# A change to a kernel

A Trainium2 kernel in Tile. Each change is traced through the code before it is run; then its result is given, and at the end why.

## The inputs

From the reference program:

~~~python
D_MODEL = 1024
BATCH = 1
SEQ = 1024
DEPTH = 1
CHUNK = 64
N_META = 16
DN_HEADS = 8
DN_DK = 128
DN_DV = 256
DN_CONV = 4
DN_QK = DN_HEADS * DN_DK
DN_V = DN_HEADS * DN_DV
SB_HEADS = 8
SB_DH = 128
SB_W = SB_HEADS * SB_DH
SB_BLOCK = 128
D_FF = -(-8 * D_MODEL // (3 * 256)) * 256
PROJ_WIDTH = 2 * DN_QK + 2 * DN_V + 2 * DN_HEADS + 3 * SB_W + 2 * D_MODEL
RMS_EPS = 1e-6
L2_EPS = 1e-6
kernel_name = 'hybrid_gdn_stickbreak_block'
_drawn_inputs = setup_inputs
def setup_inputs(seed: int = 0) -> dict:
    key = jax.random.key(seed)
    ks = jax.random.split(key, 20)
    f32 = jnp.float32
    def nrm(k, shape, fan_in):
        return jax.random.normal(k, shape, f32) * (fan_in ** -0.5)
    def gain(k, n):
        return 1.0 + 0.02 * jax.random.normal(k, (DEPTH, n), f32)
    dt = jnp.exp(jax.random.uniform(ks[7], (DEPTH, DN_HEADS), f32) * (math.log(0.1) - math.log(1e-3)) + math.log(1e-3))
    return {
        'x': jax.random.normal(ks[0], (BATCH, SEQ, D_MODEL), f32),
        'meta_tokens': jax.random.normal(ks[1], (N_META, D_MODEL), f32),
        'norm_mix_gain': gain(ks[2], D_MODEL),
        'w_in': nrm(ks[3], (DEPTH, D_MODEL, PROJ_WIDTH), D_MODEL),
        'conv_q': nrm(ks[4], (DEPTH, DN_CONV, DN_QK), DN_CONV),
        'conv_k': nrm(ks[5], (DEPTH, DN_CONV, DN_QK), DN_CONV),
        'conv_v': nrm(ks[6], (DEPTH, DN_CONV, DN_V), DN_CONV),
        'dn_a_log': jnp.log(jax.random.uniform(ks[8], (DEPTH, DN_HEADS), f32, 1.0, 16.0)),
        'dn_dt_bias': dt + jnp.log(-jnp.expm1(-dt)),
        'dn_out_norm_gain': gain(ks[9], DN_DV),
        'sb_q_norm_gain': gain(ks[10], SB_DH),
        'sb_k_norm_gain': gain(ks[11], SB_DH),
        'w_branch_dn': nrm(ks[12], (DEPTH, DN_V, D_MODEL), DN_V),
        'w_branch_sb': nrm(ks[13], (DEPTH, SB_W, D_MODEL), SB_W),
        'w_out': nrm(ks[14], (DEPTH, D_MODEL, D_MODEL), D_MODEL),
        'norm_ffn_gain': gain(ks[15], D_MODEL),
        'w_ffn_in': nrm(ks[16], (DEPTH, D_MODEL, 2 * D_FF), D_MODEL),
        'w_ffn_out': nrm(ks[17], (DEPTH, D_FF, D_MODEL), D_FF),
    }
def setup_inputs(seed=0):
    import zlib
    import numpy as np
    out = dict(_drawn_inputs(seed))
    spreads = {}
    factors = {'norm_mix_gain': 3.92,
     'dn_out_norm_gain': 8.0,
     'sb_q_norm_gain': 24.999,
     'sb_k_norm_gain': 25.452,
     'norm_ffn_gain': 12.824}
    for name, (base, spread) in spreads.items():
        noise = np.random.default_rng([zlib.crc32(name.encode()), seed]).standard_normal(out[name].shape)
        drawn = base * np.exp(spread * noise) if base else spread * noise
        out[name] = __import__('jax').numpy.asarray(drawn.astype(out[name].dtype))
    for name, factor in factors.items():
        out[name] = (out[name] * factor).astype(out[name].dtype)
    return out
~~~

## The kernel

This version passes the check below. Parts that the changes do not touch are left out, as marked.

~~~python
from contextlib import ExitStack
import numpy as np
import concourse.bass as bass
import concourse.tile as tile
from concourse import mybir
from concourse.masks import make_identity
F32 = mybir.dt.float32
R32 = mybir.dt.float32r
AF = mybir.ActivationFunctionType
ALU = mybir.AluOpType
AX = mybir.AxisListType
P = 128
D = 1024
KT = D // P
S = 1024
NM = 16
T = S + NM
NC = S // P
H = 8
DFF = 2816
NF = DFF // P
EPS = 1e-6
NK0 = 2
HSC = float(128 ** -0.5)
CONV_CHUNKS = ((0, 348), (344, 350), (690, 350))
FULL_CHUNKS = ((0, 348), (348, 346), (694, 346))
REAL_CHUNKS = ((NM, 512), (NM + 512, 512))
START_CHUNKS = ((0, 264), (260, 392), (648, 392))
PIECES = ((0, 272), (272, 384), (656, 384))
def bc(ap, shape):
    return ap.broadcast_to(shape)
def build(tc, ctx, hT, w_mix, w_ab, w_bd, w_bs, w_o, w_fi, w_fo, small, adt, outT):
    nc = tc.nc
    PS = bass.MemoryType.PSUM
    DR = bass.MemoryType.DRAM
    cp = ctx.enter_context(tc.tile_pool(name="cp", bufs=1))
    wp = ctx.enter_context(tc.tile_pool(name="wp", bufs=2))
    slab = ctx.enter_context(tc.tile_pool(name="slab", bufs=16))
    dram = ctx.enter_context(tc.tile_pool(name="dram", bufs=1, space=DR))
    dramr = ctx.enter_context(tc.tile_pool(name="dramr", bufs=3, space=DR))
    ps_st = ExitStack()
    psp = ps_st.enter_context(tc.tile_pool(name="psp", bufs=3, space=PS))
    def pool(name, bufs, side=None):
        st = ExitStack()
        return st.enter_context(tc.tile_pool(name=name, bufs=bufs, side=side, reuse_waits="tile")), st
    def pj():
        return psp.tile([P, 512], F32, tag="pj", name="pj", bufs=3)
    def ptr():
        return psp.tile([P, 512], F32, tag="ptr", name="ptr", bufs=2)
    def pch():
        return psp.tile([P, 512], F32, tag="pch", name="pch", bufs=2)
    def pout():
        return psp.tile([P, 512], F32, tag="pout", name="pout", bufs=1)
    ident = cp.tile([P, P], F32, name="ident")
    make_identity(nc, ident)
    ones = cp.tile([P, P], F32, name="ones")
    nc.gpsimd.memset(ones, 1.0)
    nhalf = cp.tile([P, 32], F32, name="nhalf")
    nc.gpsimd.memset(nhalf, -0.5)
    def pow_nhalf(out, in_):
        n = in_.shape[-1]
        nc.gpsimd.tensor_tensor(out, in_, nhalf[: in_.shape[0], :n], op=ALU.pow)
    sm = cp.tile([P, 148], F32, name="sm")
# ... lines 64 to 70 left out
    ad = cp.tile([P, 16], F32, name="ad")
    nc.sync.dma_start(ad, adt.partition_broadcast(P))
    def load_w(src, eng=None):
        wr = wp.tile([P, KT, P], F32, name="wr")
        nc.sync.dma_start(wr, src.rearrange("p (k c) -> p k c", c=P))
        wh = wp.tile([P, KT, P], R32, name="wh")
        wl = wp.tile([P, KT, P], R32, name="wl")
        nc.scalar.copy(wh, wr)
        (eng or nc.vector).tensor_tensor(wl, wr, wh.bitcast(F32), op=ALU.subtract)
        return wh, wl
    def mm3(ps, pairs):
        n = 3 * len(pairs)
        i = 0
        for (ah, al, bh, bl) in pairs:
            for (u, v) in ((ah, bh), (ah, bl), (al, bh)):
                nc.tensor.matmul(ps, u, v, start=(i == 0), stop=(i == n - 1))
                i += 1
    def projs(tiles, src, chunks):
        xh, xl = src
        for ci, (s, n) in enumerate(chunks):
            for (wh, wl), evac, m in tiles:
                ps = pj()
                mm3(ps[:m, :n], [(wh[:, k, :m], wl[:, k, :m], xh[k][:, s:s + n], xl[k][:, s:s + n])
                                 for k in range(KT)])
                evac(ci, ps[:m, :n], s, n)
    def proj(w, src, chunks, evac):
        projs([(w, evac, P)], src, chunks)
    rows_d = dram.tile([2, 9, H, P], F32, name="rows_d")
    odn_d = dram.tile([2 * H, P, S], F32, name="odn_d")
    osb_d = dram.tile([H, P, S], F32, name="osb_d")
    zs_d = dram.tile([2 * H, P, S], F32, name="zs_d")
    kt_d = dram.tile([H, P, T], F32, name="kt_d")
    kd_d = dram.tile([H, P, NC, P], F32, name="kd_d")
    tt_d = dram.tile([H, P, S], F32, name="tt_d")
    da_d = dram.tile([H, P, S], F32, name="da_d")
    h2_d = dram.tile([KT, P, S], F32, name="h2_d")
    act_d = dram.tile([NF, P, S], F32, name="act_d")
    gate_d = dram.tile([2 * KT, P, S], F32, name="gate_d")
    xh = [slab.tile([P, T], R32, tag="s", name=f"xh{k}") for k in range(KT)]
    xl = [slab.tile([P, T], R32, tag="s", name=f"xl{k}") for k in range(KT)]
# ... lines 111 to 113 left out
    p0 = p0ctx.enter_context(tc.tile_pool(name="p0", bufs=1))
    for pi, (s, n) in enumerate(PIECES):
        hx = p0.tile([P, KT, n], F32, name=f"hx{pi}")
# ... lines 117 to 119 left out
        if pi == 0:
            war = cp.tile([P, KT, 16], F32, name="war")
            nc.sync.dma_start(war, w_ab.rearrange("p (k c) -> p k c", c=16))
            wah = cp.tile([P, KT, 16], R32, name="wah")
            nc.scalar.copy(wah, war)
            wal = cp.tile([P, KT, 16], R32, name="wal")
            nc.vector.tensor_tensor(wal, war, wah.bitcast(F32), op=ALU.subtract)
            wk0 = [load_w(w_mix[8 + h], nc.gpsimd) for h in range(NK0)]
    POOLK = (2, 5)
    def sums(pi):
# ... lines 130 to 137 left out
        sq = p0.tile([P, KT, 384], F32, name="sq")
# ... lines 139 to 145 left out
        rs = p0.tile([1, 384], F32, name="rs")
# ... lines 147 to 151 left out
        rr = p0.tile([P, 4], F32, name="rr", bufs=2)
# ... lines 153 to 165 left out
    def norm(pi, prow):
# ... lines 167 to 170 left out
        row = p0.tile([P, 384], F32, name="row")
# ... lines 172 to 187 left out
    gp, gp_st = pool("gp", 2)
    sml, sml_st = pool("sml", 1)
    beta = sml.tile([P, 9, H], F32, name="beta")
    nbe = sml.tile([P, 9, H], F32, name="nbe")
    egl = sml.tile([P, 9, H], F32, name="egl")
    rka = sml.tile([P, 9, H], F32, name="rka")
    sea = sml.tile([P, 9, H], F32, name="sea")
    ttm = sml.tile([NM, H, NM], F32, name="ttm")
    dtm = sml.tile([NM, H, NM], F32, name="dtm")
    dnc, dnc_st = pool("dnc", 1)
    p1, p1_st = pool("p1", 1)
    pk, pk_st = pool("pk", 2, "right")
    bias = pk.tile([P, 9, H, 2], F32, name="bias", bufs=1)
    ekd = pk.tile([P, 9, H], F32, name="ekd", bufs=1)
    def chain(*gens):
        for g in gens:
            yield from g
    def merge(*gens):
        gens = list(gens)
        while gens:
            for g in list(gens):
                if next(g, merge) is merge:
                    gens.remove(g)
    blk = dnc.tile([P, 8], F32, name="blk")
    nc.gpsimd.affine_select(out=blk, in_=ones[:, :8], pattern=[[-16, 8]], compare_op=ALU.is_ge,
                            fill=0.0, base=0, channel_multiplier=1)
    nc.gpsimd.affine_select(out=blk, in_=blk, pattern=[[16, 8]], compare_op=ALU.is_ge,
                            fill=0.0, base=15, channel_multiplier=-1)
    id16 = dnc.tile([P, 16], F32, name="id16")
    nc.vector.tensor_reduce(out=id16, in_=ident.rearrange("p (b i) -> p i b", i=16), axis=AX.X, op=ALU.add)
    blk2 = dnc.tile([P, 2], F32, name="blk2")
    nc.vector.tensor_reduce(out=blk2, in_=blk.rearrange("p (k two) -> p two k", two=2), axis=AX.X, op=ALU.add)
    m16 = dnc.tile([P, 32], F32, name="m16")
# ... lines 221 to 223 left out
    def gates(n):
        for _ in range(n):
            j = next(gi)
            spill_tile(72 + j, gate_d[j], False)
            yield
    def spill_tile(m, dst, silu):
        w = load_w(w_mix[m])
        def ev(ci, ps, s, n):
            gt = gp.tile([P, 512], F32, name="gt")
            nc.scalar.activation(gt, ps, AF.Sigmoid)
            if silu:
                nc.vector.tensor_tensor(gt, gt, ps, op=ALU.mult)
            nc.sync.dma_start(dst[:, ci * 512:(ci + 1) * 512], gt)
        proj(w, xn, REAL_CHUNKS, ev)
    def conv_evac(y, m):
        def ev(ci, ps, s, n):
            o = s if ci == 0 else s + 4
            e = s + n
            nc.scalar.activation(y[:, o:e], ps[:, o - s:n], AF.Copy, scale=cw[:, m, 3:4])
            for j in (2, 1, 0):
                sh = 3 - j
                oo = max(o, sh)
                nc.vector.scalar_tensor_tensor(y[:, oo:e], ps[:, oo - s - sh:n - sh], cw[:, m, j:j + 1],
                                               y[:, oo:e], op0=ALU.mult, op1=ALU.add)
            sg = gp.tile([P, 512], F32, tag="gt", name="sg")
            nc.scalar.activation(sg[:, :e - o], y[:, o:e], AF.Sigmoid)
            nc.vector.tensor_tensor(y[:, o:e], y[:, o:e], sg[:, :e - o], op=ALU.mult)
        return ev
    def conv_tile(y, m):
        proj(load_w(w_mix[m]), xn, CONV_CHUNKS, conv_evac(y, m))
    def tokview(t):
        return t.rearrange("p (n t) -> p n t", t=P)
    full = p1.tile([P, P], F32, name="full")
    nc.gpsimd.affine_select(out=full, in_=ones, pattern=[[1, P]], compare_op=ALU.is_ge,
                            fill=0.0, base=0, channel_multiplier=-1)
    suf = p1.tile([P, P], F32, name="suf")
    nc.gpsimd.affine_select(out=suf, in_=ones, pattern=[[-1, P]], compare_op=ALU.is_gt,
                            fill=0.0, base=0, channel_multiplier=1)
    loc = p1.tile([P, P], F32, name="loc")
    nc.gpsimd.tensor_copy(loc, full)
    nc.gpsimd.memset(loc[0:64, 64:128], 0.0)
    b2m = p1.tile([P, P], F32, name="b2m")
    nc.gpsimd.memset(b2m, 0.0)
    nc.gpsimd.tensor_copy(b2m[0:64, 0:64], suf[0:64, 0:64])
    nc.gpsimd.tensor_scalar(out=b2m[64:128, 64:128], in0=full[64:128, 64:128], scalar1=-1.0, scalar2=None,
                            op0=ALU.mult)
    abT = p1.tile([16, T], F32, name="abT")
    def ev_ab(ci, ps, s, n):
        nc.scalar.copy(abT[:, s:s + n], ps)
    yk0 = [pk.tile([P, T], F32, name="yk", bufs=3) for h in range(NK0)]
    projs([((wah, wal), ev_ab, 16)] + [(wk0[h], conv_evac(yk0[h], 8 + h), P) for h in range(NK0)],
          xn, START_CHUNKS)
    pab = ptr()
    for n in range(NC):
        nc.tensor.transpose(pab[:, n * 16:(n + 1) * 16], abT[:, NM + n * P:NM + (n + 1) * P], ident[:16, :16])
    nc.tensor.transpose(pab[:16, 128:144], abT[:, 0:NM], ident[:16, :16])
    ab = p1.tile([P, 9, 16], F32, name="ab")
    nc.vector.memset(ab, 0.0)
    nc.vector.tensor_copy(ab[:, 0:8, :], pab[:, 0:128].rearrange("p (n c) -> p n c", c=16))
    nc.vector.tensor_copy(ab[:16, 8, :], pab[:16, 128:144])
    sh = (P, 9, H)
    a = p1.tile([P, 9, H], F32, name="a")
    nc.vector.tensor_tensor(a, ab[:, :, 0:8], bc(ad[:, 8:16].unsqueeze(1), sh), op=ALU.add)
    nab = p1.tile([P, 9, H], F32, name="nab")
    nc.vector.scalar_tensor_tensor(nab, a, -1.0, a, op0=ALU.mult, op1=ALU.min)
    e = p1.tile([P, 9, H], F32, name="e")
    nc.scalar.activation(e, nab, AF.Exp)
    u = p1.tile([P, 9, H], F32, name="u")
    nc.vector.tensor_scalar(out=u, in0=e, scalar1=2.0, scalar2=None, op0=ALU.add)
    nc.vector.reciprocal(u, u)
    nc.vector.tensor_tensor(u, u, e, op=ALU.mult)
    u2 = p1.tile([P, 9, H], F32, name="u2")
    nc.vector.tensor_tensor(u2, u, u, op=ALU.mult)
    lnu = p1.tile([P, 9, H], F32, name="lnu")
    nc.vector.tensor_scalar(out=lnu, in0=u2, scalar1=1.0 / 19, scalar2=None, op0=ALU.mult)
    for c in (17, 15, 13, 11, 9, 7, 5, 3):
        nc.vector.scalar_tensor_tensor(lnu, lnu, 1.0 / c, u2, op0=ALU.add, op1=ALU.mult)
    nc.vector.scalar_tensor_tensor(lnu, lnu, 1.0, u, op0=ALU.add, op1=ALU.mult)
    nc.vector.tensor_scalar(out=lnu, in0=lnu, scalar1=2.0, scalar2=None, op0=ALU.mult)
    nc.vector.scalar_tensor_tensor(lnu, a, 0.0, lnu, op0=ALU.max, op1=ALU.add)
    na = p1.tile([P, 8], F32, name="na")
    nc.scalar.activation(na, ad[:, 0:8], AF.Exp)
    nc.vector.tensor_scalar(out=na, in0=na, scalar1=-1.0, scalar2=None, op0=ALU.mult)
    g = p1.tile([P, 9, H], F32, name="g")
    nc.vector.memset(g, 0.0)
    nc.vector.tensor_tensor(g[:, 0:8, :], lnu[:, 0:8, :], bc(na.unsqueeze(1), (P, 8, H)), op=ALU.mult)
    nc.vector.tensor_tensor(g[:16, 8, :], lnu[:16, 8, :], na[:16], op=ALU.mult)
    nc.scalar.activation(beta, ab[:, :, 8:16], AF.Sigmoid)
    gf = g.rearrange("p n h -> p (n h)")
    pg = ptr()
    for j, m in enumerate((loc, b2m, full, suf, ones)):
        nc.tensor.matmul(pg[:, j * 72:(j + 1) * 72], m, gf, start=True, stop=True)
    def pgv(j):
        return pg[:, j * 72:(j + 1) * 72].rearrange("p (n h) -> p n h", h=H)
    gl = p1.tile([P, 72], F32, name="gl")
    nc.vector.tensor_copy(gl, pg[:, 0:72])
    nc.vector.tensor_scalar(out=bias[:, :, :, 0], in0=pgv(0), scalar1=-1.0, scalar2=None, op0=ALU.mult)
    nc.vector.tensor_copy(bias[:, :, :, 1], pgv(1))
    eg = p1.tile([P, 9, H], F32, name="eg")
    nc.scalar.activation(eg, pgv(2), AF.Exp)
    nc.scalar.activation(ekd, pgv(3), AF.Exp)
# ... lines 325 to 329 left out
    rws = p1.tile([72, 2, P], F32, name="rws")
    nc.scalar.copy(rws, prw[:72, 0:256].rearrange("p (a b) -> p a b", b=P))
    nc.sync.dma_start(rows_d.rearrange("a n h t -> (n h) a t"), rws)
    growm = p1.tile([NM, H, NM], F32, name="growm")
    nc.sync.dma_start(growm, rows_d[0, 8, :, 0:NM].partition_broadcast(NM))
    nc.vector.tensor_tensor(growm, growm, bc(bias[:16, 8, :, 0].unsqueeze(2), (NM, H, NM)), op=ALU.add)
    nc.gpsimd.affine_select(out=growm, in_=growm, pattern=[[0, H], [1, NM]], compare_op=ALU.is_ge,
                            fill=-1e30, base=0, channel_multiplier=-1)
    nc.scalar.activation(dtm, growm, AF.Exp)
    p1_st.close()
# ... lines 340 to 342 left out
    def keys_rows(h):
        gr = pk.tile([P, NC, P], F32, name="gr")
        nc.sync.dma_start(gr, rows_d[0, 0:NC, h, :].partition_broadcast(P))
        kst[h] = {"gr": gr}
    def keys_bias(h):
        gr = kst[h]["gr"]
        g4 = gr.rearrange("p n (a b) -> p n a b", a=2)
        nc.vector.tensor_tensor(g4, g4, bc(bias[:, 0:NC, h, :].unsqueeze(3), (P, NC, 2, 64)), op=ALU.add)
        nc.gpsimd.affine_select(out=gr, in_=gr, pattern=[[0, NC], [1, P]], compare_op=ALU.is_ge,
                                fill=-1e30, base=0, channel_multiplier=-1)
    def keys_exp(h):
        gr = kst[h]["gr"]
        nc.scalar.activation(gr, gr, AF.Exp)
    def keys_tr(h):
        yk = ykt[h]
        kT = pk.tile([P, NC, P], F32, name="kT")
        so = pk.tile([P, 9], F32, name="so")
        nc.gpsimd.memset(so[:, 8:9], 0.0)
        sq = pk.tile([P, P], F32, name="sqx", bufs=1)
# ... lines 362 to 375 left out
    def keys_norm(h):
        so = kst[h]["so"]
        rk = rka[:, :, h]
        nc.gpsimd.tensor_scalar(out=rk, in0=so, scalar1=EPS, scalar2=None, op0=ALU.add)
        nc.gpsimd.tensor_tensor(rk, rk, nhalf[:, :9], op=ALU.pow)
        sr_ = pk.tile([P, 9], F32, name="rk")
        nc.gpsimd.tensor_tensor(sr_, rk, beta[:, :, h], op=ALU.mult)
        nc.gpsimd.tensor_tensor(sea[:, :, h], rk, ekd[:, :, h], op=ALU.mult)
        nc.gpsimd.tensor_tensor(nbe[:, :, h], nbe[:, :, h], rk, op=ALU.mult)
        kst[h]["s"] = sr_
    def keys_kk(h):
        yk = ykt[h]
        ks = [yk[:, NM + n * P:NM + (n + 1) * P] for n in range(NC)]
        pkk = [pch() for q in range(2)]
        for q in range(2):
            for j in range(4):
                nc.tensor.matmul(pkk[q][:, j * P:(j + 1) * P], ks[4 * q + j], ks[4 * q + j], start=True, stop=True)
        pm = pout()
        nc.tensor.matmul(pm[:16, 0:16], yk[:, 0:NM], yk[:, 0:NM], start=True, stop=True)
        kst[h].update(pkk=pkk, pm=pm)
    def keys_row(h):
        prk = ptr()
        nc.tensor.transpose(prk[:9, :P], kst[h]["s"], ident)
        rkr = pk.tile([9, P], F32, name="rkr")
        nc.scalar.copy(rkr, prk[:9, :P])
        rkd = dramr.tile([T], F32, name="rkd")
        nc.sync.dma_start(rkd[0:NM].unsqueeze(0), rkr[8:9, 0:NM])
        nc.sync.dma_start(rkd[NM:T].rearrange("(n t) -> n t", t=P), rkr[0:8, :])
        kst[h]["rkd"] = rkd
    def keys_lt(h):
        k = kst[h]
        gr = k["gr"]
        nc.vector.tensor_tensor(gr, gr, bc(rka[:, 0:NC, h].unsqueeze(2), (P, NC, P)), op=ALU.mult)
        lt = ap_.tile([P, NC, P], F32, name="lt", bufs=3)
# ... lines 410 to 412 left out
        cmpd = pk.tile([P, 9, 16], F32, name="cmpd")
# ... lines 414 to 417 left out
    def keys_rowx(h):
        k = kst[h]
        nc.sync.dma_start(da_d[h], k["gr"].rearrange("p n t -> p (n t)"))
        rowx = pk.tile([P, T], F32, name="rowx", bufs=1)
        nc.sync.dma_start(rowx, k["rkd"].partition_broadcast(P))
        k["rowx"] = rowx
    def keys_kd(h):
        kT = kst[h]["kT"]
        nc.vector.tensor_tensor(kT, kT, bc(sea[:, 0:NC, h].unsqueeze(2), (P, NC, P)), op=ALU.mult)
    def keys_kd_store(h):
        nc.sync.dma_start(kd_d[h], kst[h]["kT"])
    def keys_scale(h):
        k = kst[h]
        lt, cmpd, rowx = k["lt"], k["cmpd"], k["rowx"]
        nc.vector.tensor_tensor(lt, lt, tokview(rowx[:, NM:]), op=ALU.mult)
        nc.vector.tensor_tensor(cmpd[:16, 8, :], cmpd[:16, 8, :], rowx[:16, 0:16], op=ALU.mult)
        tmp = pk.tile([P, NC, 8, 16], F32, name="tmp", bufs=1)
        nc.vector.tensor_tensor(tmp, lt.rearrange("p n (b i) -> p n b i", i=16),
                                bc(blk.unsqueeze(1).unsqueeze(3), (P, NC, 8, 16)), op=ALU.mult)
        k["tmp"] = tmp
    def keys_diag(h):
        k = kst[h]
        nc.vector.tensor_reduce(out=k["cmpd"][:, 0:NC, :], in_=k["tmp"].rearrange("p n b i -> p n i b"),
                                axis=AX.X, op=ALU.add)
    def keys_diag_store(h):
        ld = dramr.tile([8, 16 * 144], F32, name="ld")
        nc.sync.dma_start(ld.rearrange("b (j f) -> (b j) f", j=16), kst[h]["cmpd"].rearrange("p n i -> p (n i)"))
        kst[h]["ld"] = ld
    def keys_diag_load(h):
        lrep = ap_.tile([P, 16, 9, 16], F32, name="lrep")
        for b in range(8):
            nc.sync.dma_start(lrep[b * 16:(b + 1) * 16].rearrange("p j n i -> p (j n i)"),
                              kst[h]["ld"][b].partition_broadcast(16))
        kst[h]["lrep"] = lrep
    def keys_c(h, part):
        k = kst[h]
        lrep = k["lrep"]
        if part == 0:
            X = k["X"] = ap_.tile([P, 9, 16], F32, name="X")
            nc.vector.tensor_copy(X, bc(id16.unsqueeze(1), (P, 9, 16)))
        X = k["X"]
        for j in ((0, 1, 2, 3, 4, 5), (6, 7, 8, 9, 10, 11, 12, 13, 14))[part]:
            w = 15 - j
            pr = ap_.tile([P, 9, 16], F32, name="pr", bufs=1)
# ... lines 462 to 467 left out
        t32 = ap_.tile([P, NC, 32], F32, name="t32")
# ... lines 469 to 472 left out
    tmf = [ap_.tile([P, NC, P], F32, name=f"tmf{i}", bufs=1) for i in range(2)]
    ttu = [ap_.tile([P, NC, 64], F32, name=f"ttu{i}", bufs=1) for i in range(2)]
    for t_ in (*tmf, *ttu):
        nc.gpsimd.memset(t_, 0.0)
    BL = [slice(32 * b, 32 * b + 32) for b in range(4)]
    lo, up = slice(0, 64), slice(64, P)
    def keys_c2(h):
        lt, t32 = kst[h]["lt"], kst[h]["t32"]
        tm, tu = tmf[h % 2], ttu[h % 2]
        def ps32(t, n):
            return t[:, 32 * n:32 * n + 32]
        def vw(t, w=32):
            return t.rearrange("p (n t) -> p n t", t=w)
# ... lines 486 to 489 left out
        m32 = ap_.tile([P, NC, 32], F32, name="m32")
# ... lines 491 to 496 left out
        xm = ap_.tile([P, NC, 32], F32, name="xm")
# ... lines 498 to 513 left out
        x32 = ap_.tile([P, NC, 32], F32, name="x32")
# ... lines 515 to 535 left out
        x64 = ap_.tile([P, NC, 64], F32, name="x64")
# ... lines 537 to 545 left out
    def dn_conv(h, js):
        for j in js:
            if (h, j) not in ycv:
                ycv[h, j] = cv.tile([P, T], F32, name=f"y{j}")
                conv_tile(ycv[h, j], h if j == 0 else 16 + 2 * h + j - 1)
    dst_ = {}
    dpp = {}
    def dn_prep(h):
        de = dpp[h % 2]
        kt = de.tile([P, T], F32, name="kt", bufs=1)
        nc.sync.dma_start(kt, kt_d[h])
        tm = dq.tile([P, NC, P], F32, name="tm")
        nc.sync.dma_start(tm.rearrange("p n t -> p (n t)"), tt_d[h])
        da = dq.tile([P, NC, P], F32, name="da")
        nc.sync.dma_start(da.rearrange("p n t -> p (n t)"), da_d[h])
        er = dq.tile([P, NC, P], F32, name="er")
# ... lines 562 to 567 left out
        sqq = dq.tile([P, S], F32, name="sqx")
# ... lines 569 to 572 left out
        cq = de.tile([P, 8], F32, name="cq", bufs=1)
# ... lines 574 to 576 left out
        cq2 = de.tile([P, 8], F32, name="cq2", bufs=1)
        nc.gpsimd.tensor_tensor(cq2, cq, cq, op=ALU.mult)
        qd = de.tile([P, NC, P], F32, name="qd", bufs=1)
        nc.gpsimd.tensor_tensor(qd, tokview(yq[:, NM:]), er, op=ALU.mult)
        ka = dq.tile([P, NC, 2, P], F32, name="ka")
        mt = de.tile([P, NC, 2, P], F32, name="mt", bufs=1)
# ... lines 583 to 604 left out
        kdm = dp.tile([NM, P], F32, name="kdm", bufs=1)
        nc.vector.tensor_scalar(out=kdm, in0=pm[:16, 0:128], scalar1=sea[:16, 8, h:h + 1], scalar2=None,
                                op0=ALU.mult)
        vbm = dp.tile([NM, 256], F32, name="vbm", bufs=1)
# ... lines 609 to 615 left out
        Sst = dp.tile([P, 256], F32, name="S", bufs=3)
        nc.vector.tensor_copy(Sst, ps0[:, 0:256])
        vb = dp.tile([P, NC, 256], F32, name="vb")
# ... lines 619 to 628 left out
    def dn_scan(h):
        ks, Sst, vb, qd, mt, cq, cq2 = dst_.pop(h)
        for hf in range(2):
            osb = dp.tile([P, 4, 256], F32, name="osb")
            so = dp.tile([P, 4], F32, name="so")
            for j in range(4):
# ... lines 635 to 637 left out
                rt = dp.tile([P, 256], F32, name="rt")
                nc.vector.scalar_tensor_tensor(rt, pks[:, 0:256], nbe[:, n, h:h + 1], vb[:, n, :],
                                               op0=ALU.mult, op1=ALU.add)
                if n < NC - 1:
                    pds = pch()
                    nc.tensor.matmul(pds[:, 0:256], mt[:, n, 0, :], rt, start=True, stop=True)
                    S2 = dp.tile([P, 256], F32, name="S", bufs=3)
                    nc.vector.scalar_tensor_tensor(S2, Sst, egl[:, n, h:h + 1], pds[:, 0:256],
                                                   op0=ALU.mult, op1=ALU.add)
                po = pout()
                nc.tensor.matmul(po[:, 0:256], qd[:, n, :], Sst, start=True, stop=False)
                nc.tensor.matmul(po[:, 0:256], mt[:, n, 1, :], rt, start=False, stop=True)
                if n < NC - 1:
                    Sst = S2
                nc.scalar.activation(osb[:, j, :], po[:, 0:256], AF.Square, accum_out=so[:, j:j + 1])
                nc.scalar.copy(osb[:, j, :], po[:, 0:256])
                yield
            f = dp.tile([P, 4], F32, name="f")
            nc.gpsimd.tensor_tensor(f, so, cq2[:, hf * 4:hf * 4 + 4], op=ALU.mult)
            nc.gpsimd.tensor_scalar(out=f, in0=f, scalar1=1.0 / 256, scalar2=EPS, op0=ALU.mult, op1=ALU.add)
            pow_nhalf(f, f)
            nc.gpsimd.tensor_tensor(f, f, cq[:, hf * 4:hf * 4 + 4], op=ALU.mult)
            for j in range(4):
                nc.vector.tensor_scalar(out=osb[:, j, :], in0=osb[:, j, :], scalar1=f[:, j:j + 1], scalar2=None,
                                        op0=ALU.mult)
            yield
            for v in range(2):
                zt = dp.tile([P, 512], F32, name="zt")
                nc.sync.dma_start(zt, zs_d[2 * h + v, :, hf * 512:(hf + 1) * 512])
                pot = ptr()
                for j in range(4):
                    nc.tensor.transpose(pot[:, j * P:(j + 1) * P], osb[:, j, v * P:(v + 1) * P], ident)
                nc.vector.scalar_tensor_tensor(zt, pot, dng[:, v:v + 1], zt, op0=ALU.mult, op1=ALU.mult)
                nc.sync.dma_start(odn_d[2 * h + v, :, hf * 512:(hf + 1) * 512], zt)
            yield
    ykt = dict(enumerate(yk0))
    def spill_evac(dst, silu):
        def ev(ci, ps, s, n):
            gt = gp.tile([P, 512], F32, name="gt")
            nc.scalar.activation(gt, ps, AF.Sigmoid)
            if silu:
                nc.vector.tensor_tensor(gt, gt, ps, op=ALU.mult)
            nc.sync.dma_start(dst[:, ci * 512:(ci + 1) * 512], gt)
        return ev
    def key_tile(h):
        ykt[h] = pk.tile([P, T], F32, name="yk", bufs=3)
        return conv_evac(ykt[h], 8 + h)
    def dn_tile(j):
        ycv[0, j] = cv.tile([P, T], F32, name=f"y{j}")
        return conv_evac(ycv[0, j], 0 if j == 0 else 16 + j - 1)
    fill = [(32 + j, REAL_CHUNKS, lambda j=j: spill_evac(zs_d[j], True)) for j in range(2 * H)]
    fill += [(72 + j, REAL_CHUNKS, lambda j=j: spill_evac(gate_d[j], False)) for j in (next(gi) for _ in range(8))]
    keyt = [(8 + h, CONV_CHUNKS, lambda h=h: key_tile(h)) for h in range(NK0, H)]
    dnt = [(0 if j == 0 else 16 + j - 1, CONV_CHUNKS, lambda j=j: dn_tile(j)) for j in range(3)]
    seq = fill[:7]
    for h, kt_ in enumerate(keyt):
        seq += [kt_] + fill[7 + 2 * h:9 + 2 * h]
    seq += fill[19:22] + dnt + fill[22:]
    due = {}
    def at(slot, fn, *args):
        due.setdefault(max(slot, 0), []).append((fn, args))
    c2s = {}
    def c2_step(h):
        if h not in c2s:
            c2s[h] = keys_c2(h)
        next(c2s[h], None)
    for h in range(H):
        b = 7 * h
        late_ = 3 * (h == 0)
        at(b - 4, keys_rows, h)
        at(b + 1 + late_, keys_bias, h)
        at(b + 2 + late_, keys_exp, h)
        at(b + 4, keys_tr, h)
        at(b + 5, keys_norm, h)
        at(b + 5, keys_kk, h)
        at(b + 6, keys_row, h)
        at(b + 6, keys_lt, h)
        at(b + 7, keys_rowx, h)
        at(b + 7, keys_kd, h)
        at(b + 8, keys_kd_store, h)
        at(b + 10, keys_scale, h)
        at(b + 11, keys_diag, h)
        at(b + 12, keys_diag_store, h)
        at(b + 13, keys_diag_load, h)
        at(b + 15, keys_c, h, 0)
        at(b + 16, keys_c, h, 1)
        for i in range(7):
            at(b + 17 + i, c2_step, h)
        at(b + 25, c2_step, h)
    PE_STEPS = (keys_tr, keys_kk, keys_row, c2_step)
    wraw, wsp = {}, {}
    def w_raw(i):
        if i < len(seq):
            wraw[i] = wp.tile([P, KT, P], F32, name="wr")
            nc.sync.dma_start(wraw[i], w_mix[seq[i][0]].rearrange("p (k c) -> p k c", c=P))
    def w_cast(i):
        if i < len(seq):
            wr = wraw.pop(i)
            wh = wp.tile([P, KT, P], R32, name="wh")
            wl = wp.tile([P, KT, P], R32, name="wl")
            nc.scalar.copy(wh, wr)
            nc.vector.tensor_tensor(wl, wr, wh.bitcast(F32), op=ALU.subtract)
            wsp[i] = wh, wl
    ET = mybir.EngineType
    w_raw(0)
    w_raw(1)
    w_cast(0)
    slot = 0
    with tc.manual_schedule(engines={ET.PE, ET.DVE, ET.Activation, ET.Pool, ET.SP}):
        for i, (m, chunks, mk) in enumerate(seq):
            ev = mk()
            wh, wl = wsp.pop(i)
            for ci, (s, n) in enumerate(chunks):
                ps = pj()
                mm3(ps[:, :n], [(wh[:, k], wl[:, k], xh[k][:, s:s + n], xl[k][:, s:s + n]) for k in range(KT)])
                if ci == 0:
                    w_raw(i + 2)
                steps = due.pop(slot, [])
                for fn, args in sorted(steps, key=lambda x: x[0] in PE_STEPS):
                    fn(*args)
                ev(ci, ps[:, :n], s, n)
                if ci == 0:
                    w_cast(i + 1)
                slot += 1
        for k in sorted(due):
            for fn, args in due[k]:
                fn(*args)
    pk_st.close()
    dpp[0], dpe_st = pool("dpe", 1, "right")
    dq, dq_st = pool("dq", 1, "right")
    first = dn_prep(0)
    for _ in range(4):
        next(first)
    ap_st.close()
    dp, dp_st = pool("dp", 2)
    dpp[1] = dp
    merge(first)
    for h in range(H - 1):
        merge(dn_scan(h), dn_prep(h + 1))
    dq_st.close()
    dpe_st.close()
    sr, sr_st = pool("sr", 1, "right")
    def split_pool(dst_h, dst_l, src):
        nc.scalar.copy(dst_h, src)
        nc.vector.tensor_tensor(dst_l, src, dst_h.bitcast(F32), op=ALU.subtract)
    sst, vst = {}, {}
    def meta_tile(px, name, n):
        t = px.tile([80, n, P], R32, name=name)
        nc.gpsimd.memset(t.bitcast(F32), 0.0)
        return t
    vms = [meta_tile(sr, f"vm{i}", 1)[:, 0] for i in range(2)]
    wms = []
    def sb_prep(h):
        sx = sl_[0] if h % 2 else sr
        qh = sx.tile([P, S], R32, name="qh")
        ql = sx.tile([P, S], R32, name="ql")
        kh = sx.tile([P, T], R32, name="kh")
        kl = sx.tile([P, T], R32, name="kl")
        w = load_w(w_mix[56 + h])
        ky = sr.tile([P, T], F32, name="ky")
        sqk = sr.tile([P, T], F32, name="sqk")
        def ev_k(ci, ps, s, n):
            nc.scalar.copy(ky[:, s:s + n], ps)
            nc.scalar.activation(sqk[:, s:s + n], ps, AF.Square)
# ... lines 802 to 807 left out
        rk = sr.tile([P, 9], F32, name="rk")
        nc.vector.tensor_scalar(out=rk, in0=pn[:, 0:9], scalar1=1.0 / 128, scalar2=EPS, op0=ALU.mult, op1=ALU.add)
        pow_nhalf(rk, rk)
        yield
        w = load_w(w_mix[48 + h])
        sqq = sr.tile([P, T], F32, name="sqk")
        def ev_q(ci, ps, s, n):
            c = slice(ci * 512, (ci + 1) * 512)
            nc.scalar.activation(sqq[:, c], ps, AF.Square)
            nc.scalar.activation(qh[:, c], ps, AF.Copy, scale=sbqg)
            nc.vector.scalar_tensor_tensor(ql[:, c], ps, sbqg, qh[:, c].bitcast(F32),
                                           op0=ALU.mult, op1=ALU.subtract)
# ... lines 820 to 822 left out
        rkr = gp.tile([P, 512], F32, tag="gt", name="rkr")[:9, :P]
        nc.scalar.copy(rkr, prk[:9, :P])
        rkd = dramr.tile([T], F32, name="rkd")
        nc.sync.dma_start(rkd[0:NM].unsqueeze(0), rkr[8:9, 0:NM])
        nc.sync.dma_start(rkd[NM:T].rearrange("(n t) -> n t", t=P), rkr[0:8, :])
        rkrow = sr.tile([P, T], F32, name="rkrow")
# ... lines 829 to 834 left out
        cq = sx.tile([P, 8], F32, name="cq")
# ... lines 836 to 838 left out
        ncq = sx.tile([P, 8], F32, name="ncq")
# ... lines 840 to 842 left out
        if h % 2 == 0:
            ws = []
            for k0 in (0, 4):
                wr = wp.tile([P, KT, P], F32, name="wr")
                for j in range(2):
                    nc.sync.dma_start(wr[:, j::2], w_mix[64 + h + j, :, k0 * P:(k0 + 4) * P]
                                      .rearrange("p (k c) -> p k c", c=P))
                wh = wp.tile([P, KT, P], R32, name="wh")
                wl = wp.tile([P, KT, P], R32, name="wl")
# ... lines 852 to 854 left out
            for j in range(2):
                px = sl_[0] if j and h % 4 else sr
                vs.append([px.tile([P, NC, P], R32, name=f"v{x}{j}") for x in "hl"] + [vms[(h // 2 % 2 + 1) * j]])
# ... lines 858 to 877 left out
    def sb_att(h):
# ... lines 879 to 881 left out
        for pr in range(NC // 2):
            nb = 2 * pr + 2
            wth = sl.tile([P, NC, 2, P], R32, name="wth")
            wtl = sl.tile([P, NC, 2, P], R32, name="wtl")
            wm = wms[pr % 2]
            for half in range(2):
                i = 2 * pr + half
                K = NM + P * (i + 1)
                nch = -(-K // 512)
                step = (-(-K // nch) + 1) // 2 * 2
                spt = sl.tile([P, T], F32, name="spt", bufs=3)
                kpt = sl.tile([P, T + 2], F32, name="kpt", bufs=2)
# ... lines 894 to 901 left out
                nc.gpsimd.affine_select(out=spt[:, dg], in_=spt[:, dg], pattern=[[-1, P]], compare_op=ALU.is_gt,
                                        fill=0.0, base=0, channel_multiplier=1)
                nc.gpsimd.affine_select(out=kpt[:, dg], in_=kpt[:, dg], pattern=[[-1, P]], compare_op=ALU.is_gt,
                                        fill=1.0, base=0, channel_multiplier=1)
                nc.gpsimd.memset(kpt[:, K:K + 1], 1.0)
                nc.vector.tensor_tensor_scan(out=kpt[:, 0:K][:, ::-1], data0=kpt[:, 0:K][:, ::-1],
# ... lines 908 to 931 left out
            ot = sl.tile([P, 256], F32, name="ot", bufs=2)
# ... lines 933 to 948 left out
    Q = ("11", "12", "21", "22")
    HS = (slice(0, 512), slice(512, 1024))
    def quad(q):
        return 4 * (q[0] == "2"), HS[q[1] == "2"]
    def sub(out, a, b, eng=None):
        (eng or nc.vector).tensor_tensor(out, a, b, op=ALU.subtract)
    def add(out, a, b, eng=None):
        (eng or nc.vector).tensor_tensor(out, a, b, op=ALU.add)
    def mul(out, a, b, eng=None):
        (eng or nc.vector).tensor_tensor(out, a, b, op=ALU.mult)
    def v4(t):
        return t.rearrange("p (a b) -> p a b", a=2)
    def ent(ts, k):
        return ts[k // 2][:, k % 2]
    def sblock(pool_, name):
        w_ = T if pool_ is slab else S
        return [[v4(pool_.tile([P, w_], R32, tag="s", name=f"{name}{i}{j}")[:, :1024]) for j in range(2)]
                for i in range(2)]
    def split2(b, i, src, eng=None):
        n = src.shape[1]
        hi, lo_ = b[i]
        nc.scalar.copy(hi[:, :n], src)
        sub(lo_[:, :n], src, hi[:, :n].bitcast(F32), eng)
    def split_of(ts, kh, name, pool_=None, eng=None):
        b = sblock(pool_ or slab, name)
        for i, t in enumerate(ts):
            split2(b, i, t[:, :min(2, kh - 2 * i)], eng)
        return b
    wsn = [0]
    def w_split(src):
        n = src.shape[1]
        wsn[0] += 1
        t = wp.tile([P, KT, P], R32, tag=("wh", "wl")[wsn[0] % 2], name="ws")
        hi, lo_ = t[:, 0:n], t[:, 4:4 + n]
        nc.scalar.copy(hi, src)
        sub(lo_, src, hi.bitcast(F32))
        return hi, lo_
    def mmw(ps, w, b, kh, more=False):
        n = 3 * kh
        i = 0
        for k in range(kh):
            bh, bl = (t[:, k % 2] for t in b[k // 2])
            for (x, y) in ((w[0][:, k], bh), (w[0][:, k], bl), (w[1][:, k], bh)):
                nc.tensor.matmul(ps, x, y, start=(i == 0 and not more), stop=(i == n - 1),
                                 skip_group_check=more)
                i += 1
    mgp, mg_st = pool("mgp", 1, "right")
    tpr, tpr_st = pool("tpr", 2, "right")
    mg = {q: [v4(mgp.tile([P, S], F32, name=f"mg{q}{i}")) for i in range(2)] for q in Q}
    late = {}
    def branch_plain(k0):
        bs = []
        for k in range(k0, k0 + 4):
            r = (tpr.tile([P, S], F32, name="stg") if k0 else
                 wp.tile([P, KT, P], F32, tag="wr", name="stg").rearrange("p k c -> p (k c)"))
            nc.sync.dma_start(r, odn_d[k])
            hi = slab.tile([P, T], R32, tag="s", name="sh")[:, :S]
            nc.scalar.copy(hi, r)
            lo_ = slab.tile([P, T], R32, tag="s", name="sl")[:, :S]
# ... lines 1008 to 1010 left out
        for m in range(KT):
            r = wp.tile([P, KT, P], F32, tag="wr", name="wr")
# ... lines 1013 to 1023 left out
    def bank(t, p=0):
        if "psf" not in late:
            return ((pj, pj, pj, pout) if t == "pa" else (ptr, ptr, pch, pch))[p]()
        psf = late["psf"]
        return psf.tile([P, 512], F32, tag=t, name=t)
    def xt(i):
        return v4(late["xp"].tile([P, S], F32, tag=f"x{i}", name="x"))
    def wt(i):
        return late["lp"].tile([P, 2, 4, P], F32, tag=f"w{i}", name="w").rearrange("p a k c -> p a (k c)")
    BQ, AQ = ("11", "21", "12", "22"), ("11", "12", "21", "22")
    def g_load(bsrc, b0, asrc, a0, kh, bt, at, steps=range(4)):
        def load_b(q):
            if bsrc is not None:
                r, hs = b0 + kh * (q[0] == "2"), HS[q[1] == "2"]
                for i, t in enumerate(bt[q]):
                    n = min(2, kh - 2 * i)
                    nc.sync.dma_start(t[:, :n], bsrc[r + 2 * i:r + 2 * i + n, :, hs].rearrange("k p s -> p k s"))
        def load_a(q):
            m, k = 4 * (q[0] == "2"), (a0 + kh * (q[1] == "2")) * P
            for i, t in enumerate(at[q]):
                nc.sync.dma_start(t[:, :, 0:kh * P],
                                  asrc[m + 2 * i:m + 2 * i + 2, :, k:k + kh * P].rearrange("m p x -> p m x"))
# ... lines 1046 to 1053 left out
    def wino_steps(kh, B, A, evac, s2=None):
        gx = nc.gpsimd
        X, Y = {}, {}
        def stage(name, ws, b, acc, more=False):
            for p in range(4):
                w = w_split(ent(ws, p)[:, 0:kh * P].rearrange("p (k c) -> p k c", c=P))
                if not more:
                    acc[p] = bank("pa" if acc is X else "pb", p)
                mmw(acc[p], w, b, kh, more)
                evac(name, p, acc[p])
        def bop(f, o, a, b, eng=None):
            for i in range(2):
                n = min(2, kh - 2 * i)
                f(B[o][i][:, :n], B[a][i][:, :n], B[b][i][:, :n], eng)
        def aop(f, o, a, b, eng=None):
            for x, y, z in zip(o, a, b):
                f(x[:, :, 0:kh * P], y[:, :, 0:kh * P], z[:, :, 0:kh * P], eng)
# ... lines 1071 to 1079 left out
        s2 = s2 or [wp.tile([P, KT, P], F32, tag="wr", name="s2").rearrange("p (a k) c -> p a (k c)", a=2)
# ... lines 1081 to 1097 left out
    def wino(*args):
        merge(wino_steps(*args))
    def u_tiles():
        return [v4(late["lp"].tile([P, S], F32, tag=f"u{i}", name="u")) for i in range(2)]
    def accumulate(C, final):
        parts = {"1": ("11",), "2": ("11",), "6": ("12",), "7": ("22",), "4": ("21",), "5": ("22",), "3": ("12",)}
        last = {"2": "11", "4": "21", "5": "22", "3": "12"}
        def evac(name, p, ps):
            for q in parts[name]:
                c = ent(C[q], p)
                add(c, c, ps)
            if name in last:
                final(last[name], p)
        return evac
    def gate(j, q, p):
        r, hs = quad(q)
        g_ = late["g"]()
        nc.sync.dma_start(g_, gate_d[j * KT + r + p, :, hs])
        return g_
    def gate_dn(q, p):
        c = ent(mg[q], p)
        mul(c, c, gate(0, q, p), nc.gpsimd if q == "21" else None)
    def sb_evac(u):
        v = []
        def gated(q, p, t, eng=None):
            mul(t, t, gate(1, q, p), eng)
            c = ent(mg[q], p)
            add(c, c, t, nc.gpsimd)
        def tmp():
            return late["g"]()
        def evac(name, p, ps):
# ... lines 1129 to 1137 left out
            elif name == "7":
                if p % 2 == 0:
                    v.append(v4(wp.tile([P, KT, P], F32, tag="wr", name="v").rearrange("p k c -> p (k c)")))
# ... lines 1141 to 1153 left out
    def slots(bs, ws):
        return ({q: [xt(i) for i in s_] for q, s_ in zip(("11", "21", "12", "22"), bs)},
                {q: [wt(i) for i in s_] for q, s_ in zip(("11", "12", "21", "22"), ws)})
# ... lines 1157 to 1162 left out
    bt = {"11": [v4(slab.tile([P, T], F32, tag="s", name="b11r")[:, :S]) for i in range(2)]}
    at = {"11": [v4(tpr.tile([P, S], F32, name="stg")) for i in range(2)]}
# ... lines 1165 to 1173 left out
    late.update(xp=xp, lp=lp, g=lambda: lp.tile([P, S], F32, tag=f"u{next(gn) % 2}", name="gt")[:, :512])
    for bq, aq, i in (("21", "12", B2), ("12", "21", B3), ("22", "22", B4)):
        bt[bq] = [xt(k) for k in i]
        at[aq] = [wt(k) for k in i]
# ... lines 1178 to 1181 left out
    late["psf"] = ctx.enter_context(tc.tile_pool(name="psf", bufs=4, space=PS, reuse_waits="tile"))
    tpr_st.close()
    lg, lg_st = pool("lg", 1)
    late.update(g=lambda: lg.tile([P, 512], F32, tag="g", name="g", bufs=5))
# ... lines 1186 to 1189 left out
    ssq = [lh.tile([P, 512], F32, name=f"ssq{i}") for i in range(2)]
# ... lines 1191 to 1198 left out
    def h2_final(q, p):
        r, hs = quad(q)
        i = int(q[1]) - 1
        c = ent(h2[q], p)
        nc.sync.dma_start(h2_d[r + p, :, hs], c)
        if not started[i]:
            started[i] = True
            nc.scalar.activation(ssq[i], c, AF.Square)
        else:
            sq = lh.tile([P, 512], F32, name="sq2", bufs=1)
            nc.scalar.activation(sq, c, AF.Square)
            add(ssq[i], ssq[i], sq, nc.vector if p == 3 and q != "11" else nc.gpsimd)
    def norm2_sum(i):
        pss = bank(("pa", "pb")[i])
        for j in range(4):
            nc.tensor.matmul(pss[:, j:j + 1], ssq[i][:, j * P:(j + 1) * P], ones[:, 0:1], start=True, stop=True)
        r2 = lh.tile([P, 4], F32, name="r2", bufs=2)
        nc.vector.tensor_scalar(out=r2, in0=pss[:, 0:4], scalar1=1.0 / D, scalar2=EPS, op0=ALU.mult, op1=ALU.add)
        pow_nhalf(r2, r2)
        return r2
    def norm2_row(r2, i):
        prow = bank(("pa", "pb")[i])
        for j in range(4):
            nc.tensor.matmul(prow[:, j * P:(j + 1) * P], bc(r2[:, j:j + 1], (P, P)), ident, start=True, stop=True)
        return prow
    def norm2_scale(q, prow):
        for k in range(4):
            c = ent(h2[q], k)
            nc.vector.scalar_tensor_tensor(c, c, gffn[:, 4 * (q[0] == "2") + k:4 * (q[0] == "2") + k + 1], prow,
                                           op0=ALU.mult, op1=ALU.mult)
    first_half = {}
    def h2_next(q, p):
        h2_final(q, p)
        if q == "22":
            nc.scalar.activation(ent(h2[q], p), ent(h2[q], p), AF.Copy, scale=gffn[:, 4 + p:5 + p])
        if q == "22" and p == 2:
            first_half["r"] = norm2_sum(0)
        if q == "12" and p == 0:
            row = norm2_row(first_half["r"], 0)
            for q_, n in (("11", "b11"), ("21", "b21")):
                norm2_scale(q_, row)
                first_half[n] = split_of(h2[q_], 4, n)
    wino(*g_load(None, 0, w_o, 0, 4, mg, wt_), accumulate(h2, h2_next))
    b11, b21 = first_half["b11"], first_half["b21"]
    def product(w, b, tag="pb"):
        ps = bank(tag)
        mmw(ps, w, b, 4)
        return ps
    def load_raw(src, t):
        nc.sync.dma_start(t, src)
        return t.rearrange("p (k c) -> p k c", c=P)
    fst = {}
    LEAD = 4
    def raw_tile(j):
        if j < 0:
            return wp.tile([P, KT, P], F32, tag="wr", name="wr").rearrange("p k c -> p (k c)")
        return fw.tile([P, S], F32, tag=f"wr{j}", name="wr")
    def raw_pair(f):
        a, b = (0, 1) if f % 2 else (-1, -1)
        return load_raw(w_fi[f], raw_tile(a)), load_raw(w_fi[NF + f], raw_tile(b))
    def ffn_a(f):
        raw = (load_raw(w_fi[f], raw_tile(-1)),) if f < LEAD else raw_pair(f)
        w1, w2 = w_split(raw[0][:, 0:4]), w_split(raw[0][:, 4:8])
        ac = fw.tile([P, S], F32, name="ac", bufs=5)
        px = product(w1, b11, "pa")
        nc.scalar.copy(ac[:, HS[1]], px)
        py = product(w2, b21)
        add(ac[:, HS[0]], ac[:, HS[1]], py)
        fst[f] = (raw if f >= LEAD else None, ac, px)
    def ffn_b(f):
# ... lines 1269 to 1271 left out
        def comb(op, a, b):
            r = fw.tile([P, 4, P], F32, tag="sc", name="sc", bufs=3)
            nc.gpsimd.tensor_tensor(r, a, b, op=op)
            return r
        def gate(hs, v):
            nc.scalar.activation(v, ac[:, hs], AF.Sigmoid)
            mul(ac[:, hs], ac[:, hs], v)
# ... lines 1279 to 1290 left out
        py = product(w5, t1)
# ... lines 1292 to 1309 left out
    rows = lh.tile([P, 512], F32, name="rows")
    nc.scalar.copy(rows, row)
    norm2_scale("12", row)
    def each(f, o, a, b, dst, eng=None):
        for i in range(2):
            if f:
                f(h2[o][i], h2[a][i], h2[b][i], eng)
            split2(dst, i, h2[o][i], eng)
# ... lines 1318 to 1333 left out
    XW = (-1, -1)
# ... lines 1335 to 1337 left out
    def ft(n):
        return v4(late["fo"].tile([P, S], F32, tag=n, name=n))
    def fslots(gi, steps):
        f0, kh, bs, ws = plan[gi]
        tiles = [[v4(raw_tile(-1)) if i < 0 else xt(i) if i < 8 else ft(f"b{i}") for i in s_]
                 for k in steps for s_ in (bs[k], ws[k])]
        bt = {BQ[k]: tiles[2 * j] for j, k in enumerate(steps)}
        at = {AQ[k]: tiles[2 * j + 1] for j, k in enumerate(steps)}
        g_load(act_d, f0, w_fo, f0, kh, bt, at, steps)
        return bt, at
# ... lines 1348 to 1360 left out
    def out_final(q, p):
        r, hs = quad(q)
        nc.sync.dma_start(outT[:, r + p, hs], ent(h3[q], p))
# ... lines 1364 to 1378 left out
def _layout(inputs):
    f = {k: np.asarray(v) for k, v in inputs.items()}
    def mt(w):
        k, m = w.shape
        return np.ascontiguousarray(
            w.reshape(k // P, P, m // P, P).transpose(2, 1, 0, 3)).reshape(m // P, P, (k // P) * P)
    hT = np.concatenate([f["meta_tokens"], f["x"][0]], axis=0).T
    hT = np.ascontiguousarray(hT.reshape(KT, P, T).transpose(1, 0, 2))
    w_in = f["w_in"][0]
    w_mix = mt(np.concatenate([w_in[:, 0:6144], w_in[:, 6160:]], axis=1))
    w_ab = np.ascontiguousarray(w_in[:, 6144:6160].reshape(KT, P, 16).transpose(1, 0, 2)).reshape(P, KT * 16)
    conv = np.concatenate([f["conv_q"][0], f["conv_k"][0], f["conv_v"][0]], axis=1)
    cw = conv.reshape(4, 32, P).transpose(2, 1, 0).reshape(P, 128)
    def col(v):
        return v.reshape(-1, P).T
# ... lines 1394 to 1397 left out
    return {
        "hT": hT, "w_mix": w_mix, "w_ab": w_ab, "w_bd": mt(f["w_branch_dn"][0]), "w_bs": mt(f["w_branch_sb"][0]),
        "w_o": mt(f["w_out"][0]), "w_fi": mt(f["w_ffn_in"][0]), "w_fo": mt(f["w_ffn_out"][0]),
        "small": np.ascontiguousarray(small), "adt": adt,
    }
TCOPT = dict(schedule_with_timeline_sim=True)
_ORDER = ("hT", "w_mix", "w_ab", "w_bd", "w_bs", "w_o", "w_fi", "w_fo", "small", "adt")
def _program(arrays):
    import concourse.bacc as bacc
    nc = bacc.Bacc("TRN2", target_bir_lowering=False, num_devices=1)
    args = [nc.dram_tensor(f"in_{n}_dram", arrays[n].shape, F32, kind="ExternalInput").ap() for n in _ORDER]
    out = nc.dram_tensor("out_0_dram", (P, KT, S), F32, kind="ExternalOutput").ap()
    with tile.TileContext(nc, **TCOPT) as tc, ExitStack() as ctx:
        build(tc, ctx, *args, out)
    return nc
def kernel(**inputs):
    from concourse.bass_utils import run_bass_kernel_spmd
    arrays = {k: np.ascontiguousarray(v) for k, v in _layout(inputs).items()}
    nc = _program(arrays)
    r = run_bass_kernel_spmd(nc, [{f"in_{k}_dram": v for k, v in arrays.items()}], core_ids=[0])
    o = np.asarray(r.results[0]["out_0_dram"])
    return np.ascontiguousarray(o.transpose(2, 1, 0)).reshape(1, S, D)
~~~

## The check

Each version is built for the chip and then run in the instruction-level simulator with its race detector on. The run must end, and the outputs must be finite and agree with the reference within bounds. A version can fail by a data race, a semaphore race, a deadlock, NaN or inf, wrong values, a read of memory that it has not written, or a refusal by the build. The simulator fills memory that was never written with NaN and refuses most reads of bytes that still belong to an earlier tile. Tile gives a tile its slot at its first write; tiles of one tag take their slots in the order in which the code first writes them, while other ready work may be reordered; a deadlock over slots is found when the kernel is built.

## Change 1, to the kernel above

~~~diff
--- before.py
+++ after.py
@@ -273,6 +273,7 @@
     yk0 = [pk.tile([P, T], F32, name="yk", bufs=3) for h in range(NK0)]
     projs([((wah, wal), ev_ab, 16)] + [(wk0[h], conv_evac(yk0[h], 8 + h), P) for h in range(NK0)],
           xn, START_CHUNKS)
+    w_first = load_w(w_mix[32])
     pab = ptr()
     for n in range(NC):
         nc.tensor.transpose(pab[:, n * 16:(n + 1) * 16], abT[:, NM + n * P:NM + (n + 1) * P], ident[:16, :16])
@@ -689,10 +690,10 @@
     fill += [(72 + j, REAL_CHUNKS, lambda j=j: spill_evac(gate_d[j], False)) for j in (next(gi) for _ in range(8))]
     keyt = [(8 + h, CONV_CHUNKS, lambda h=h: key_tile(h)) for h in range(NK0, H)]
     dnt = [(0 if j == 0 else 16 + j - 1, CONV_CHUNKS, lambda j=j: dn_tile(j)) for j in range(3)]
-    seq = fill[:7]
+    seq = fill[:5]
     for h, kt_ in enumerate(keyt):
-        seq += [kt_] + fill[7 + 2 * h:9 + 2 * h]
-    seq += fill[19:22] + dnt + fill[22:]
+        seq += [kt_] + fill[5 + 2 * h:7 + 2 * h]
+    seq += fill[17:21] + dnt + fill[21:]
     due = {}
     def at(slot, fn, *args):
         due.setdefault(max(slot, 0), []).append((fn, args))
@@ -702,7 +703,7 @@
             c2s[h] = keys_c2(h)
         next(c2s[h], None)
     for h in range(H):
-        b = 7 * h
+        b = 10 + 7 * (h - NK0) if h >= NK0 else 5 * h
         late_ = 3 * (h == 0)
         at(b - 4, keys_rows, h)
         at(b + 1 + late_, keys_bias, h)
@@ -719,11 +720,11 @@
         at(b + 11, keys_diag, h)
         at(b + 12, keys_diag_store, h)
         at(b + 13, keys_diag_load, h)
-        at(b + 15, keys_c, h, 0)
-        at(b + 16, keys_c, h, 1)
+        at(b + 17, keys_c, h, 0)
+        at(b + 18, keys_c, h, 1)
         for i in range(7):
-            at(b + 17 + i, c2_step, h)
-        at(b + 25, c2_step, h)
+            at(b + 19 + i, c2_step, h)
+        at(b + 27, c2_step, h)
     PE_STEPS = (keys_tr, keys_kk, keys_row, c2_step)
     wraw, wsp = {}, {}
     def w_raw(i):
@@ -739,9 +740,8 @@
             nc.vector.tensor_tensor(wl, wr, wh.bitcast(F32), op=ALU.subtract)
             wsp[i] = wh, wl
     ET = mybir.EngineType
-    w_raw(0)
+    wsp[0] = w_first
     w_raw(1)
-    w_cast(0)
     slot = 0
     with tc.manual_schedule(engines={ET.PE, ET.DVE, ET.Activation, ET.Pool, ET.SP}):
         for i, (m, chunks, mk) in enumerate(seq):
~~~

### Trace

1. The diff, hunk by hunk.
   - Hunk 1 adds `w_first = load_w(w_mix[32])` after `projs(...)`. It touches the `wp` tags `wr`, `wh` and `wl`, two buffers each.
   - Hunk 2 changes `seq`: 5 leading fill tiles instead of 7, slices starting at 5 instead of 7, and a tail of `fill[17:21] + dnt + fill[21:]`.
   - Hunk 3 changes `b`: `5 * h` for h below 2, else `10 + 7 * (h - 2)`. It moves every `keys_*` step, and so the order of accesses to the `pk`, `ap_`, `dramr` and PSUM tags.
   - Hunk 4 moves `keys_c` to b+17 and b+18, and `c2_step` to b+19 through b+25 and b+27.
   - Hunk 5 replaces `w_raw(0)` and `w_cast(0)` with `wsp[0] = w_first`; `w_raw(1)` stays.

2. Hunks 1 and 5, the weights. `seq[0]` is `fill[0]`, with m = 32 + 0, so `w_mix[32]` is the right source. `load_w` returns `wh, wl`, the same pair that `w_cast` stores, and `wh[:, k]` then has shape [P, P]. In the `wr` ring, wk0[0] and wk0[1] come first, w_first third and `w_raw(1)` fourth. The third needs wk0[0]'s raw tile, which was read when it was cast. For `wh` and `wl` the third needs the matmuls of wk0[0] in `projs`, which precede it in the code. At i = 0, `w_raw(2)` takes the raw slot of w_first, whose casts are already issued. `w_cast(1)` takes the halves of wk0[1], also finished by `projs`. The weight path closes.

3. Legality of the new call: it is `load_w` with the default vector engine, a DMA into SBUF, a scalar copy to R32 and a vector subtraction, all in SBUF. Nothing in it touches PSUM, and no new tag appears, so space is unchanged.

4. Hunk 2, coverage. `fill` has 16 + 8 = 24 entries. The new pieces are 0..4, then for the six keys 5..6, 7..8, up to 15..16, then 17..20, then 21..23. All 24 appear once. Slot counts: 5 fills take 0..9; key tile 2 takes 10..12; each further key comes 7 slots later, at 17, 24, 31, 38 and 45. Fills end at 51, the four tail fills take 52..59, `dnt` takes 60..68 and the last three fills take 69..74. The total is 75 slots, as before.

5. Is each key tile evacuated before its readers? Key 2 has b = 10, is evacuated in slots 10..12, and `keys_tr` reads it at 14. Key 7 has b = 45, is evacuated in 45..47 and read at 49. For the `yk` ring of three, key 3 is first written at slot 17 and needs yk 0, whose reader `keys_kk(0)` is at slot 5. Key 4 at 24 needs yk 1, read last at slot 10. This ring closes.

6. The `gr` ring. `keys_rows` creates `gr = pk.tile([P, NC, P], F32, name="gr")` with no `bufs` override, and the pool is `pool("pk", 2, "right")`: two slots. The first write is `nc.sync.dma_start(gr, rows_d[...])`, at slot b-4. The printed last reader is in `keys_rowx`: `nc.sync.dma_start(da_d[h], k["gr"]...)`, at slot b+7. With the new b values 0, 5, 10, 17, 24, 31, 38, 45:
   - gr(0) is written at slot 0 (max(-4, 0)) and read last at slot 7.
   - gr(1) is written at slot 1 and read last at slot 12.
   - gr(2) is written at slot 6 and read last at slot 17.
   - gr(3) is written at slot 13 and needs gr(1), released at slot 12.
   - gr(4) is written at slot 20 and needs gr(2), released at slot 17.
   - gr(7) is written at slot 41 and needs gr(5), released at slot 38.

7. Does the third tile find a slot? gr(2) needs the buffer of gr(0). Slot 6 sorts its steps with non-PE ones first: `keys_lt(0)`, `keys_bias(1)`, `keys_rows(2)`, then `keys_row(0)`. The store of gr(0) to `da_d[0]` comes only with `keys_rowx(0)` at slot 7. Before the change gr(2) was written at 14 - 4 = 10, after slot 7, so the order was sound there.

8. Can the slot 7 store overtake the slot 6 load? Both are `nc.sync.dma_start`, and the loop runs under `tc.manual_schedule(engines={ET.PE, ET.DVE, ET.Activation, ET.Pool, ET.SP})`, which names SP, so SP takes its instructions in code order. The Trainium skill's DMA page states that a DMA's semaphore wait happens on the issuing sequencer before dispatch, not in the DMA engines. So the load of gr(2) holds the SP stream until gr(0) is released, and its release depends on the store behind it in that stream. The cycle is load gr(2), release gr(0), store to `da_d[0]`, SP order, load gr(2). gr(1) cannot help either: its own readers reach slot 12. The cycle rests entirely on printed lines.

9. Other rings. `rowx` (one buffer) is written at 7 and read at 10 for h = 0, then written at 12. `tmp` (one buffer) covers 10..11, then 15..16. `kT` covers 4..8 for h = 0, and its third tile is at 14. `cmpd` covers 6..12, and its third is at 16. These close.

10. `lt` has three buffers: lt(3) is written at 17 + 6 = 23, while `c2_step(0)` now runs at 19..25 and 27. Formerly it was written at 27, after that generator's last step at 25. `keys_c2` is partly left out, so its last read of `lt` cannot be placed; this stays a second, open suspicion.

11. `tmf` and `ttu` by parity: c2(0) ends at 27 and c2(2) starts at 29; c2(1) ends at 32 and c2(3) starts at 36. The last step is 45 + 27 = 72, below 75. Moving `keys_c` later only lengthens the life of `lrep`: 13..18 for h = 0, with the next written at 18, where `keys_c(0, 1)` was queued in `due` first. These close.

12. Weighing. The weight preload, the coverage of `seq` and the key tile timing hold. The compressed start for h = 0 and 1 places `keys_rows(2)` at slot 6, one slot before `keys_rowx(0)` frees its buffer, on the same ordered SP stream. This is certain on any schedule that keeps the manual order, and it ranks above the open `lt` question, which would be the same class of fault. The forecast is a slot deadlock, found when the kernel is built.

Verdict before the run: it deadlocks (chance of passing: 4 in 100).

### Result

The version deadlocked.

~~~text
DeadlockException: Deadlock detected!
Tile gr_1024 (needed by I-1025, InstDMACopy from kernel.py::346) is waiting for a slot of tag 'gr' (without tag= or offset=, a tile's tag is its name) of pool 'pk' (bufs=2); all of that tag's slots are held by gr_766, gr_801.
Tile gt_1103 (needed by I-1104, InstActivation from kernel.py::678) is waiting for a slot of tag 'gt' (without tag= or offset=, a tile's tag is its name) of pool 'gp' (bufs=2); all of that tag's slots are held by gt_1033, gt_1071.
If the tiles on a line above must be live at the same time, raise bufs= for their tag or give some of them another tag.
  line 1416, in kernel: nc = _program(arrays)
  line 1410, in _program: with tile.TileContext(nc, **TCOPT) as tc, ExitStack() as ctx:
~~~

## Trying a fix

Steps 6 to 8 found this: gr_1024 is the gr of head 2, loaded at slot 6, while gr_766 and gr_801, heads 0 and 1, hold both slots. The waiting gt_1103 follows from the halted streams. Loading at `b - 3` puts it behind `keys_rowx(0)` in slot 7.

~~~diff
--- before.py
+++ after.py
@@ -706,5 +706,5 @@
         b = 10 + 7 * (h - NK0) if h >= NK0 else 5 * h
         late_ = 3 * (h == 0)
-        at(b - 4, keys_rows, h)
+        at(b - 3, keys_rows, h)
         at(b + 1 + late_, keys_bias, h)
         at(b + 2 + late_, keys_exp, h)
~~~

In slot 7 `keys_rowx(0)` is queued first and the sort is stable, so the store precedes the load of the third gr. Head 3 loads at 14, after slot 12, and every `keys_bias` stays at least four slots later except head 0. No space is added. The open risk is `lt`: its fourth tile comes at slot 23, while `c2_step(0)` runs to 27, and left-out PSUM use may clash too. Chance of passing: 48 in 100.

The patched version passed the check.

The run confirms that the later load cures the slot deadlock for the check; the patched version was not run on a chip. It also passed with the fourth `lt` at slot 23. The price is one slot of lead for the `gr` loads of heads 1 to 7. "except head 0" is false: head 0 loads at slot 0 and `keys_bias(0)` runs at 4, also four later. The PSUM risk was a guess at left-out lines.

## Why change 1 failed

The deciding rule is that a tile's first write needs a free slot while a manually scheduled engine keeps code order. The slot rule is stated with the check; the fixed SP order is read from the code and fits the message. Before the change `b = 7 * h` protected these lines: the third `gr` was loaded at slot 10, after the freeing store at slot 7.

On a chip. The build stops while the instructions are being ordered, so no program exists and nothing reaches a chip.

The trace in hindsight. Steps 6 to 8 decided it and hold. Step 1 overstates one point: hunk 3 leaves `b` at 0 for h = 0, so it moves the steps of the other heads only.

Step 10 rested on the left-out lines of `keys_c2`. The patched version keeps lt(3) at slot 23, with `c2_step(0)` still to come at 23, 24, 25 and 27, and it passed. The doubt is therefore settled for the check: the narrowed spacing of `lt` made no deadlock.

To carry over. When a hand-timed schedule is compressed, recompute for every tag the slot of each first write against the slot of the last access of each earlier tile that still holds one of the tag's `bufs` buffers. Do this first where the load and the freeing store share one engine whose order is fixed.
